# A change to a kernel

A Trainium2 kernel in Tile. Each change is traced through the code before it is run; then its result is given, and at the end why.

## The inputs

From the reference program:

~~~python
D_MODEL = 1024
BATCH = 1
SEQ = 256
DEPTH = 2
CTX_LEN = 256
GRID_W = 64
ATT_HEADS = 8
ATT_KV_HEADS = 2
ATT_GROUP = ATT_HEADS // ATT_KV_HEADS
ATT_HEAD_DIM = 64
WINDOW = 128
ATT_BLOCK = 128
BAND_SIDE = WINDOW // ATT_BLOCK
ROPE_BASE = 10000.0
ML_HEADS = 4
ML_DK = 64
ML_DV = 128
ML_CONV_W = 3
HG_HEADS = 4
HG_DK = 64
HG_DV = 128
CHUNK = 64
D_FF = ((8 * D_MODEL // 3 + 127) // 128) * 128
N_BRANCH = 3
N_SUB = 3
N_MOD = 3 * N_SUB
EPS = 1e-6
ATT_Q = ATT_HEADS * ATT_HEAD_DIM
ATT_KV = ATT_KV_HEADS * ATT_HEAD_DIM
ML_QK = ML_HEADS * ML_DK
ML_V = ML_HEADS * ML_DV
HG_K = HG_HEADS * HG_DK
HG_V = HG_HEADS * HG_DV
COLUMN_SIZES = (ATT_Q, ATT_KV, ATT_KV,
                ML_QK, ML_QK, ML_V, ML_V, 2 * ML_HEADS, 2 * ML_HEADS,
                HG_K, HG_K, HG_K, HG_V, HG_V,
                N_BRANCH * D_MODEL)
D_IN = sum(COLUMN_SIZES)
kernel_name = "hybrid_swa_mlstm_hgrn2_diffusion_block"
_drawn_inputs = setup_inputs
def setup_inputs(seed: int = 0) -> dict:
    key = jax.random.key(seed)
    ks = jax.random.split(key, 24)
    f32 = jnp.float32
    def nrm(k, shape, scale):
        return jax.random.normal(k, shape, f32) * scale
    return {
        "x": nrm(ks[0], (BATCH, SEQ, D_MODEL), 1.0),
        "c": nrm(ks[1], (BATCH, D_MODEL), 1.0),
        "ctx": nrm(ks[2], (BATCH, CTX_LEN, D_MODEL), 1.0),
        "c_ctx": nrm(ks[3], (D_MODEL,), 1.0),
        "w_ada": nrm(ks[4], (DEPTH, D_MODEL, N_MOD * D_MODEL), 0.5 * D_MODEL ** -0.5),
        "b_ada": nrm(ks[5], (DEPTH, N_MOD * D_MODEL), 0.02),
        "norm_pre": 1.0 + nrm(ks[6], (DEPTH, N_SUB, D_MODEL), 0.02),
        "norm_post": 1.0 + nrm(ks[7], (DEPTH, N_SUB, D_MODEL), 0.02),
        "ffn_w1": nrm(ks[8], (DEPTH, 2, D_MODEL, D_FF), D_MODEL ** -0.5),
        "ffn_w3": nrm(ks[9], (DEPTH, 2, D_MODEL, D_FF), D_MODEL ** -0.5),
        "ffn_w2": nrm(ks[10], (DEPTH, 2, D_FF, D_MODEL), D_FF ** -0.5),
        "w_in": nrm(ks[11], (DEPTH, D_MODEL, D_IN), D_MODEL ** -0.5),
        "att_sink": nrm(ks[12], (DEPTH, ATT_HEADS), 0.5),
        "ml_conv": nrm(ks[13], (DEPTH, ML_CONV_W, 2 * ML_QK), ML_CONV_W ** -0.5),
        "ml_f_bias": jnp.linspace(3.0, 6.0, ML_HEADS, dtype=f32) + nrm(ks[14], (DEPTH, 2, ML_HEADS), 0.1),
        "ml_norm": 1.0 + nrm(ks[15], (DEPTH, ML_V), 0.02),
        "hg_lb_logits": nrm(ks[16], (DEPTH, HG_K), 0.1),
        "hg_norm": 1.0 + nrm(ks[17], (DEPTH, HG_V), 0.02),
        "w_branch_att": nrm(ks[18], (DEPTH, ATT_Q, D_MODEL), ATT_Q ** -0.5),
        "w_branch_ml": nrm(ks[19], (DEPTH, ML_V, D_MODEL), ML_V ** -0.5),
        "w_branch_hg": nrm(ks[20], (DEPTH, HG_V, D_MODEL), HG_V ** -0.5),
        "w_out": nrm(ks[21], (DEPTH, D_MODEL, D_MODEL), D_MODEL ** -0.5),
    }
def setup_inputs(seed=0):
    import zlib
    import numpy as np
    out = dict(_drawn_inputs(seed))
    spreads = {}
    factors = {'norm_pre': 3.966,
     'norm_post': 5.436,
     'att_sink': 8.0,
     'ml_norm': 8.0,
     'hg_lb_logits': 8.0,
     'hg_norm': 8.0}
    for name, (base, spread) in spreads.items():
        noise = np.random.default_rng([zlib.crc32(name.encode()), seed]).standard_normal(out[name].shape)
        drawn = base * np.exp(spread * noise) if base else spread * noise
        out[name] = __import__('jax').numpy.asarray(drawn.astype(out[name].dtype))
    for name, factor in factors.items():
        out[name] = (out[name] * factor).astype(out[name].dtype)
    return out
~~~

## The kernel

This version passes the check below. Parts that the changes do not touch are left out, as marked.

~~~python
import numpy as np
import concourse.bacc as bacc
import concourse.bass as bass
import concourse.tile as tile
from concourse import mybir
from concourse.bass_utils import run_bass_kernel_spmd
F32 = mybir.dt.float32
F32R = mybir.dt.float32r
I32 = mybir.dt.int32
U8 = mybir.dt.uint8
AF = mybir.ActivationFunctionType
ALU = mybir.AluOpType
AX = mybir.AxisListType
PSUM = bass.MemoryType.PSUM
D = 1024
KD = 8
LX = 256
LC = 256
T = LC + LX
DFF = 2816
KF = DFF // 128
DEPTH = 2
EPS = 1e-6
GRID_W = 64
ROPE_BASE = 10000.0
OFF_AQ, OFF_AK, OFF_MQ, OFF_MV, OFF_MO = 0, 512, 768, 1280, 1792
OFF_GATE, OFF_HQ, OFF_HF, OFF_HI, OFF_HG, OFF_BR = 2304, 2320, 2576, 3088, 3600, 4112
C_ID, C_SEL, C_M = 0, 128, 130
NCONST = 386
R_MLN, R_HGN, R_CONV = 0, 8, 16
XS = (256, 512, 0)
CS = (0, 256, 1)
NSLAB = 30
NCAR = 18
NRAW, NHI = 3, 4
ACC, BX, MX = 3, 2, 3
def consts():
    cf = np.zeros((128, NCONST), np.float32)
    i = np.arange(128)
    cf[:, C_ID:C_ID + 128] = np.eye(128)
    cf[:, C_M:C_M + 128] = np.where(i[None, :] <= i[:, None], 0.0, -1e30)
    cf[:, C_M + 128:C_M + 256] = np.where(i[None, :] >= i[:, None], 0.0, -1e30)
    for s in range(2):
        cf[:, C_SEL + s] = (i % 32 == s)
    rows = LX // GRID_W
    row = np.repeat(np.arange(rows, dtype=np.float32), GRID_W)
    col = np.tile(np.arange(GRID_W, dtype=np.float32), rows)
    inv = (np.float32(ROPE_BASE) ** (-np.arange(16, dtype=np.float32) / np.float32(16))).astype(np.float32)
    dp = i % 64
    pos = np.where((dp < 32)[:, None], row[None, :], col[None, :]).astype(np.float32)
    ang = (pos * inv[dp % 16][:, None]).astype(np.float32)
    sgn = np.where(dp % 32 < 16, -1.0, 1.0)[:, None]
    cos = np.cos(ang.astype(np.float64)).astype(np.float32)
    sin = (np.sin(ang.astype(np.float64)) * sgn).astype(np.float32)
    rope = np.stack([cos * np.float32(0.125), sin * np.float32(0.125), cos, sin], axis=1).astype(np.float32)
    lv = np.zeros((128, 7, 128), np.float32)
    for n in range(7):
        h = 1 << n
        lv[:, n, :] = (i[:, None] // (2 * h) == i[None, :] // (2 * h)) & (i[:, None] // h != i[None, :] // h)
    return cf, lv, rope
def body(tc, I, out, dbg=None):
    nc = tc.nc
    with tc.tile_pool(name="cst", bufs=1) as cst, \
            tc.tile_pool(name="slab", bufs=NSLAB) as slabp, \
            tc.tile_pool(name="tmp", bufs=4) as tmpp, \
            tc.tile_pool(name="sm", bufs=8) as smp, \
            tc.tile_pool(name="stg", bufs=3) as stg, \
            tc.tile_pool(name="acc", bufs=ACC, space=PSUM) as accp, \
            tc.tile_pool(name="bx", bufs=BX, space=PSUM) as bxp, \
            tc.tile_pool(name="mx", bufs=MX, space=PSUM) as mxp:
        cnt = [0]
        def nm(p):
            cnt[0] += 1
            return f"{p}{cnt[0]}"
        def slab(dt=F32, shape=(128, 2, 512)):
            return slabp.tile(list(shape), dt, name=nm("s"), tag="s")
        def tmp(shape=(128, 512)):
            return tmpp.tile(list(shape), F32, name=nm("t"), tag="t")
        def tmb(shape=(128, 512)):
            return tmpp.tile(list(shape), F32, name=nm("u"), tag="u")
        def small(shape, dt=F32):
            return smp.tile(list(shape), dt, name=nm("m"), tag="m")
        def acc(shape=(128, 512)):
            return accp.tile(list(shape), F32, name=nm("a"), tag="a")
        def bx(shape=(128, 512)):
            return bxp.tile(list(shape), F32, name=nm("b"), tag="b")
        def mx(shape=(128, 512)):
            return mxp.tile(list(shape), F32, name=nm("x"), tag="x")
        def mark(label):
            if dbg is not None:
                dbg.append((label, nc.cur_bb.bb.instructions[-1].name))
        def cap(t, p0, np_, base, dims):
            v = t[p0:p0 + np_]
            return bass.AP(v.tensor, v.offset + base, [list(v.ap[0])] + [list(d) for d in dims])
        mm = nc.tensor.matmul
        V = nc.vector
        S = nc.scalar
        G = nc.gpsimd
        cf = cst.tile([128, C_M], F32, name="cf")
        nc.sync.dma_start(cf, I["cf"][:, 0:C_M])
        idr = cst.tile([128, 128], F32R, name="idr")
        mkr = cst.tile([128, 2, 128], F32R, name="mkr")
        lvm = cst.tile([128, 7, 128], U8, name="lvm")
        ident = cf[:, C_ID:C_ID + 128]
        ones = cst.tile([128, 1], F32, name="ones")
        V.memset(ones, 1.0)
        one1 = ones[:, 0:1]
        XT = cst.tile([128, KD, T], F32, name="XT")
        mods = [cst.tile([128, 72, 2], F32, name=f"mod{l}") for l in range(DEPTH)]
        nsink = cst.tile([128, DEPTH, 8], F32, name="nsink")
        fbias = cst.tile([64, DEPTH], F32, name="fbias")
        sc = cst.tile([128, KD, 32], F32, name="sc")
        lbc = cst.tile([128, 2, 2], F32, name="lbc")
        par = {}
        def rows_to_cols(parts, n, name, dma):
            t = tmp((128, 128))
            for r0, cnt_, src in parts:
                dma(t[r0:r0 + cnt_], src)
            ps = mx((128, n))
            nc.tensor.transpose(ps, t[:n, :], ident[:n, :n])
            c = cst.tile([128, n], F32, name=name)
            V.tensor_copy(c, ps)
            return c
        def setup_cond():
            c = rows_to_cols([(0, 8, I["c"].rearrange("b (k p) -> (b k) p", p=128)),
                              (8, 8, I["c_ctx"].rearrange("(k p) -> k p", p=128))], 16, "cc", nc.sync.dma_start)
            V.memset(sc, 0.0)
            S.activation(sc[:, :, 0:2], c.rearrange("p (s k) -> p k s", s=2), AF.Silu)
            par["b0"] = rows_to_cols([(0, 72, I["b_ada"][0].rearrange("(k p) -> k p", p=128))], 72, "pb0", nc.scalar.dma_start)
            par["pre"] = rows_to_cols([(0, 48, I["norm_pre"].rearrange("l s (k p) -> (l s k) p", p=128))], 48, "ppre",
                                      nc.scalar.dma_start)
        def setup_params():
            q = nc.gpsimd
            dma = q.dma_start
            par["post"] = rows_to_cols([(0, 48, I["norm_post"].rearrange("l s (k p) -> (l s k) p", p=128))], 48, "ppost", dma)
            par["b1"] = rows_to_cols([(0, 72, I["b_ada"][1].rearrange("(k p) -> k p", p=128))], 72, "pb1", dma)
            par["mix"] = rows_to_cols([(0, 8, I["ml_norm"].rearrange("l (k p) -> (l k) p", p=128)),
                                       (8, 8, I["hg_norm"].rearrange("l (k p) -> (l k) p", p=128)),
                                       (16, 24, I["ml_conv"].rearrange("l w (k p) -> (l w k) p", p=128)),
                                       (40, 4, I["hg_lb_logits"].rearrange("l (k p) -> (l k) p", p=128))], 44, "pmix", dma)
            lraw = slab(shape=(128, 7, 128))
            dma(lraw, I["lv"])
            V.tensor_copy(lvm, lraw)
            mraw = tmp((128, 256))
            dma(mraw, I["cf"][:, C_M:NCONST])
            V.tensor_copy(idr, ident)
            V.tensor_copy(mkr, mraw.rearrange("p (a b) -> p a b", a=2))
            for l in range(DEPTH):
                dma(nsink[:, l, :], I["att_sink"][l:l + 1, :].to_broadcast([128, 8]))
            V.tensor_scalar(nsink, nsink, -1.0, None, op0=ALU.mult)
            V.memset(fbias, 0.0)
            for l in range(DEPTH):
                for d in range(2):
                    dma(fbias[32 * d:32 * d + 4, l:l + 1], I["ml_f_bias"][l, d].rearrange("(h o) -> h o", o=1))
            lg = par["mix"][:, 40:44]
            a, b = lg[:, 0:2], lg[:, 2:4]
            m, ea, eb = small((128, 2)), small((128, 2)), small((128, 2))
            V.tensor_tensor(m, a, b, op=ALU.max)
            V.tensor_tensor(ea, a, m, op=ALU.subtract)
            V.tensor_tensor(eb, b, m, op=ALU.subtract)
            S.activation(ea, ea, AF.Exp)
            S.activation(eb, eb, AF.Exp)
            V.tensor_tensor(m, ea, eb, op=ALU.add)
            V.reciprocal(m, m)
            V.tensor_tensor(ea, ea, m, op=ALU.mult)
            V.tensor_tensor(eb, eb, m, op=ALU.mult)
            V.tensor_tensor(eb, ea, eb, op=ALU.add)
            V.tensor_tensor(lbc[:, 0, :], eb, ea, op=ALU.subtract)
            V.tensor_scalar(lbc[:, 1, :], lbc[:, 0, :], -1.0, 1.0, op0=ALU.mult, op1=ALU.add)
        def load_tokens():
            src = [I["ctx"][0, 0:128], I["ctx"][0, 128:256], I["x"][0, 0:128], I["x"][0, 128:256]]
            tiles = []
            for a in src:
                t = slab(shape=(128, 1024))
                nc.sync.dma_start(t, a)
                tiles.append(t)
            for d in range(KD):
                ps = acc()
                for b in range(4):
                    nc.tensor.transpose(ps[:, 128 * b:128 * b + 128], tiles[b][:, 128 * d:128 * d + 128], ident)
                if d % 2:
                    V.tensor_copy(XT[:, d, :], ps)
                else:
                    S.copy(XT[:, d, :], ps)
        def raw_load(src, nk, t=None):
            if t is None:
                t = stg.tile([128, 4, 256], F32, name=nm("raw"), tag="raw", bufs=NRAW)
            nc.sync.dma_start(t[:, :nk], src.rearrange("(k p) c -> p k c", p=128))
            return t
        def unit(src, nk, hold=False):
            res = []
            for b in range(0, nk, 4):
                n = min(4, nk - b)
                raw = raw_load(src[128 * b:128 * (b + n)], n)
                if hold:
                    hi, lo = slab(F32R, (128, 4, 256)), slab(F32R, (128, 4, 256))
                else:
                    hi = stg.tile([128, 4, 256], F32R, name=nm("wh"), tag="wh", bufs=NHI)
                    lo = stg.tile([128, 4, 256], F32R, name=nm("wl"), tag="wl", bufs=NHI)
                S.copy(hi[:, :n], raw[:, :n])
                V.tensor_tensor(lo[:, :n], raw[:, :n], hi[:, :n].bitcast(F32), op=ALU.subtract)
                res += [(hi[:, i], lo[:, i]) for i in range(n)]
            return res
        def mm3(ps, w, c0, h, a, b, first, last):
            n = len(w)
            for i in range(n):
                hi, lo = w[i]
                hi, lo = hi[:, c0:c0 + 128], lo[:, c0:c0 + 128]
                mm(ps, hi, h[i][:, 0, a:b], start=first and i == 0, stop=False)
                mm(ps, hi, h[i][:, 1, a:b], start=False, stop=False)
                mm(ps, lo, h[i][:, 0, a:b], start=False, stop=last and i == n - 1)
        def mod_unit(l, u):
            raw = [raw_load(I["w_ada"][l, 512 * i:512 * i + 512, 256 * u:256 * u + 256], 4) for i in range(2)]
            ps = mx((128, 256))
            for k in range(KD):
                j = 32 * (k % 4)
                mm(ps[j:j + 32, :], sc[:, k, :], raw[k // 4][:, k % 4, :], start=k < 4, stop=k >= 4, tile_position=(0, j))
            sb = tmp((128, 256))
            V.tensor_copy(sb, ps)
            p2 = mx((128, 2, 2))
            for i in range(2):
                mm(p2[:, i, :], sb[:, 128 * i:128 * i + 128], cf[:, C_SEL:C_SEL + 2], start=True, stop=True)
            V.tensor_tensor(mods[l][:, 2 * u:2 * u + 2, :], p2, par[f"b{l}"][:, 2 * u:2 * u + 2, None].to_broadcast([128, 2, 2]),
                            op=ALU.add)
        def gvec(name, r0, n):
            return par[name][:, r0:r0 + n, None].to_broadcast([128, n, 2])
        def pre_cols(l, j, d0, n):
            A = small((128, n, 2))
            V.scalar_tensor_tensor(A, mods[l][:, 24 * j + 8 + d0:24 * j + 8 + d0 + n, :], 1.0, gvec("pre", 8 * (3 * l + j) + d0, n),
                                   op0=ALU.add, op1=ALU.mult)
            return A
        def post_cols(l, j, w):
            g = small((128, 8, 2))
            V.scalar_tensor_tensor(g, mods[l][:, 24 * j + 16:24 * j + 24, :], w, gvec("post", 8 * (3 * l + j), 8),
                                   op0=ALU.mult, op1=ALU.mult)
            return g
        def rsqrt_cols(ps, n, scale):
            t, i1, y, b = small((128, n)), small((128, n), I32), small((128, n)), small((128, n))
            V.tensor_scalar(t, ps, scale, EPS, op0=ALU.mult, op1=ALU.add)
            V.tensor_scalar(i1, t.bitcast(I32), 1, None, op0=ALU.logical_shift_right)
            V.tensor_scalar(y.bitcast(I32), i1, -1.0, float(0x5F3759DF), op0=ALU.mult, op1=ALU.add)
            V.tensor_scalar(t, t, -0.5, None, op0=ALU.mult)
            for _ in range(3):
                V.tensor_tensor(b, y, y, op=ALU.mult)
                V.tensor_tensor(b, b, t, op=ALU.mult)
                V.scalar_tensor_tensor(y, b, 1.5, y, op0=ALU.add, op1=ALU.mult)
            return y
        def row_bcast(y, j0, nb, ps):
            for b in range(nb):
                mm(ps[:, 128 * b:128 * b + 128], y[:, j0 + b:j0 + b + 1].to_broadcast([128, 128]), ident, start=True, stop=True)
        def col_sums(ps, j0, sq, nb, first, last):
            for b in range(nb):
                mm(ps[:, j0 + b:j0 + b + 1], sq[:, 128 * b:128 * b + 128], one1, start=first and b == 0, stop=last and b == nb - 1)
        class Pre:
            def __init__(self, l, j):
                self.l, self.j = l, j
                self.h = [None] * KD
                self.A = None
            def chunk(self, d, A, st, r):
                lo, hi, s = st
                if self.h[d] is None:
                    self.h[d] = slab(F32R)
                h, B = self.h[d], mods[self.l][:, 24 * self.j + d, s:s + 1]
                u = tmp((128, 256))
                V.scalar_tensor_tensor(u, XT[:, d, lo:hi], A[:, s:s + 1], r, op0=ALU.mult, op1=ALU.mult)
                S.activation(h[:, 0, lo:hi], u, AF.Identity, bias=B, scale=1.0)
                V.scalar_tensor_tensor(h[:, 1, lo:hi], u, B, h[:, 0, lo:hi].bitcast(F32), op0=ALU.add, op1=ALU.subtract)
            def run(self, st, r):
                if self.A is None:
                    self.A = pre_cols(self.l, self.j, 0, KD)
                for d in range(KD):
                    self.chunk(d, self.A[:, d, :], st, r)
        def square_sum(dst, a, b, eng):
            S.activation(dst[:, a:b], XT[:, 0, a:b], AF.Square)
            for d in range(1, KD):
                q = tmp()
                S.activation(q[:, a:b], XT[:, d, a:b], AF.Square)
                eng.tensor_tensor(dst[:, a:b], dst[:, a:b], q[:, a:b], op=ALU.add)
        class Post:
            def __init__(self, l, j, w, streams):
                self.mk = (l, j, w)
                self.streams = streams
                self.cs = {}
            def begin(self, y, st):
                self.y = y
                self.aY, self.aG, self.aX, self.SX = st
                a, b = self.streams[0][0], self.streams[-1][1]
                square_sum(self.SX, a, b, G)
                R = smp.tile([128, KD, 2, 3], F32, name=nm("R"), tag="R", bufs=2)
                g = post_cols(*self.mk)
                V.memset(R[:, :, :, 0:1], 1.0)
                V.tensor_copy(R[:, :, :, 2], g)
                V.tensor_tensor(R[:, :, :, 1], g, g, op=ALU.mult)
                self.R = R
            def chunk(self, d, ps, sts):
                R = self.R
                y = self.y(d)
                a, b = sts[0][0], sts[-1][1]
                for lo, hi, s in sts:
                    S.activation(y[:, lo:hi], ps[:, lo:hi], AF.Copy, scale=R[:, d, s, 2:3])
                if d < 6:
                    qy, qg, qx = (self.aY, self.aG, self.aX) if d == 0 else (tmb(), tmp(), tmb())
                    S.activation(qy[:, a:b], ps[:, a:b], AF.Square)
                    for lo, hi, s in sts:
                        S.activation(qg[:, lo:hi], ps[:, lo:hi], AF.Square, scale=R[:, d, s, 2:3])
                    V.tensor_tensor(qx[:, a:b], XT[:, d, a:b], y[:, a:b], op=ALU.mult)
                    if d:
                        for acc_, q, e in ((self.aY, qy, V), (self.aG, qg, G), (self.aX, qx, G)):
                            e.tensor_tensor(acc_[:, a:b], acc_[:, a:b], q[:, a:b], op=ALU.add)
                    return
                for lo, hi, s in sts:
                    qy, qx = tmp((128, 256)), tmb((128, 256))
                    S.activation(qy, ps[:, lo:hi], AF.Square)
                    V.tensor_tensor(qx, ps[:, lo:hi], XT[:, d, lo:hi], op=ALU.mult)
                    if d == 6:
                        cs = self.cs[s] = mx((128, 2, 4))
                        for i, q in ((3, self.SX), (0, self.aY), (1, self.aG), (2, self.aX)):
                            for t in range(2):
                                mm(cs[:, t, i:i + 1], q[:, lo + 128 * t:lo + 128 * t + 128], one1, start=i == 3 and t == 0, stop=False)
                    cs = self.cs[s]
                    for t in range(2):
                        tk = slice(128 * t, 128 * t + 128)
                        mm(cs[:, t, 0:2], qy[:, tk], R[:, d, s, 0:2], start=False, stop=False)
                        mm(cs[:, t, 2:3], qx[:, tk], R[:, d, s, 2:3], start=False, stop=d == 7 and t == 1)
            def finish(self, st, pre):
                lo, hi, s = st
                t = small((128, 2, 4))
                V.tensor_scalar(t, self.cs[s], 1.0 / D, None, op0=ALU.mult)
                y1 = rsqrt_cols(t[:, :, 0], 2, 1.0)
                r = mx((128, 256))
                row_bcast(y1, 0, 2, r)
                if pre is not None:
                    m = small((128, 2))
                    V.tensor_tensor(m, t[:, :, 1], y1, op=ALU.mult)
                    V.scalar_tensor_tensor(m, t[:, :, 2], 2.0, m, op0=ALU.mult, op1=ALU.add)
                    V.tensor_tensor(m, m, y1, op=ALU.mult)
                    V.tensor_tensor(m, m, t[:, :, 3], op=ALU.add)
                    V.tensor_scalar(m, m, 0.0, None, op0=ALU.max)
                    y2 = rsqrt_cols(m, 2, 1.0)
                    r2 = mx((128, 256))
                    row_bcast(y2, 0, 2, r2)
                for d in range(KD):
                    yt = self.y(d)[:, lo:hi]
                    xt = XT[:, d, lo:hi]
                    V.tensor_tensor(yt, yt, r, op=ALU.mult)
                    V.tensor_tensor(xt, xt, yt, op=ALU.add)
                    if pre is not None:
                        if pre.A is None:
                            pre.A = pre_cols(pre.l, pre.j, 0, KD)
                        pre.chunk(d, pre.A[:, d, :], st, r2)
        fillers = []
        def fill(n=1):
            for _ in range(n):
                if fillers:
                    fillers.pop(0)()
        def passes(accs, h, sts):
            for lo, hi, _ in sts:
                grp = accs[:ACC]
                for i in range(KD):
                    for ps, w, c0 in grp:
                        mm3(ps[:, lo:hi], w[i:i + 1], c0, h[i:i + 1], lo, hi, i == 0, i == KD - 1)
                for ps, w, c0 in accs[ACC:]:
                    mm3(ps[:, lo:hi], w, c0, h, lo, hi, True, True)
        def ffn(l, f, h, post, streams, pre):
            a, b = streams[0][0], streams[-1][1]
            W1, W3, W2 = I["ffn_w1"][l, f], I["ffn_w3"][l, f], I["ffn_w2"][l, f]
            g = []
            def gate(p1, p3):
                t = tmb()
                S.activation(t[:, a:b], p1[:, a:b], AF.Silu)
                V.tensor_tensor(t[:, a:b], t[:, a:b], p3[:, a:b], op=ALU.mult)
                gt = slab(F32R)
                S.copy(gt[:, 0, a:b], t[:, a:b])
                V.tensor_tensor(gt[:, 1, a:b], t[:, a:b], gt[:, 0, a:b].bitcast(F32), op=ALU.subtract)
                g.append(gt)
            for gi in range(KF // 2):
                cols = slice(256 * gi, 256 * gi + 256)
                if gi == 0:
                    u1, u3 = unit(W1[:, cols], KD), unit(W3[:, cols], KD)
                    ps = [acc(), acc(), acc(), acc()]
                    passes([(ps[0], u1, 0), (ps[1], u1, 128), (ps[2], u3, 0), (ps[3], u3, 128)], h, streams)
                else:
                    u1 = unit(W1[:, cols], KD)
                    ps = [acc(), acc()]
                    for c in range(2):
                        mm3(ps[c][:, a:b], u1, 128 * c, h, a, b, True, True)
                    u3 = unit(W3[:, cols], KD)
                    ps += [acc(), acc()]
                    for c in range(2):
                        mm3(ps[2 + c][:, a:b], u3, 128 * c, h, a, b, True, True)
                for c in range(2):
                    gate(ps[c], ps[2 + c])
                fill(2)
            st = [slab(), slab()]
            ys = {}
            def ysl(d):
                if d // 2 not in ys:
                    ys[d // 2] = slab()
                return ys[d // 2][:, d % 2]
            for dg in range(4):
                cols = slice(256 * dg, 256 * dg + 256)
                if dg == 0:
                    post.begin(ysl, [st[i // 2][:, i % 2] for i in range(4)])
                ps = [acc(), acc()]
                groups = [streams] if dg < 3 else [[st] for st in streams]
                for sts in groups:
                    a, b = sts[0][0], sts[-1][1]
                    for k0 in range(0, KF, 8):
                        nk = min(8, KF - k0)
                        u2 = unit(W2[128 * k0:128 * (k0 + nk), cols], nk)
                        for c in range(2):
                            mm3(ps[c][:, a:b], u2, 128 * c, g[k0:k0 + nk], a, b, k0 == 0, k0 + nk == KF)
                    for c in range(2):
                        post.chunk(2 * dg + c, ps[c], sts)
                    if dg == 3:
                        post.finish(sts[0], pre)
                fill(2)
        def proj(Win, col0, n, h, a, b, cb):
            for u in range(n):
                w = unit(Win[:, col0 + 256 * u:col0 + 256 * u + 256], KD)
                for c in range(2):
                    ps = acc()
                    mm3(ps[:, a:b], w, 128 * c, h, a, b, True, True)
                    cb(2 * u + c, ps)
        def proj_tok(Win, col0, h, dst):
            for u in range(2):
                w = unit(Win[:, col0 + 256 * u:col0 + 256 * u + 256], KD)
                for t in range(4):
                    ps = acc((128, 256))
                    tk = slice(128 * t, 128 * t + 128)
                    for k in range(KD):
                        hi, lo = w[k]
                        mm(ps, h[k][:, 0, tk], hi, start=k == 0, stop=False)
                        mm(ps, h[k][:, 0, tk], lo, start=False, stop=False)
                        mm(ps, h[k][:, 1, tk], hi, start=False, stop=k == KD - 1)
                    S.copy(dst[t // 2][:, t % 2, 256 * u:256 * u + 256], ps)
        def split_to(dst, src):
            S.copy(dst[0], src)
            V.tensor_tensor(dst[1], src, dst[0].bitcast(F32), op=ALU.subtract)
        def readout(O, hds, gcol, res, a, b):
            n = (b - a) // 128
            cs = mx((128, 4 * len(hds)))
            for i, hd in enumerate(hds):
                t = tmp()
                S.activation(t[:, a:b], O[i][:, a:b], AF.Square)
                col_sums(cs, n * i, t[:, a:b], n, i == 0, i == len(hds) - 1)
                S.activation(res[hd][:, a:b], O[i][:, a:b], AF.Copy, scale=par["mix"][:, gcol + hd:gcol + hd + 1])
            y = rsqrt_cols(cs[:, :n * len(hds)], n * len(hds), 1.0 / 128)
            for i, hd in enumerate(hds):
                r = mx()
                row_bcast(y, n * i, n, r[:, a:b])
                V.tensor_tensor(res[hd][:, a:b], res[hd][:, a:b], r[:, a:b], op=ALU.mult)
        class Carriers:
            def __init__(self, n):
                self.t = [slab() for _ in range(n)]
                self.f4 = list(range(n))
                self.f2 = []
            def lowest(self):
                self.low = min(getattr(self, 'low', 99), len(self.f4))
            def a4(self):
                i = self.f4.pop(0)
                self.lowest()
                return (self.t[i], i, None)
            def a2(self):
                if not self.f2:
                    i = self.f4.pop(0)
                    self.f2 += [(i, 0), (i, 1)]
                i, k = self.f2.pop(0)
                return (self.t[i][:, k], i, k)
            def free(self, *hs):
                for _, i, k in hs:
                    if k is None:
                        self.f4.append(i)
                    elif (i, 1 - k) in self.f2:
                        self.f2.remove((i, 1 - k))
                        self.f4.append(i)
                    else:
                        self.f2.append((i, k))
        def r32(t):
            return t.bitcast(F32R)
        def mix(l, h, post, need_c, pre):
            streams = [CS, XS] if need_c else [XS]
            a, b = streams[0][0], 512
            st0 = 0 if need_c else 1
            nst = 2 - st0
            Win = I["w_in"][l]
            C = Carriers(NCAR)
            FBh, KSh, QPh, HVh = ([C.a4(), C.a4()] for _ in range(4))
            Fb, KS, QP, HV = ([t[0] for t in x] for x in (FBh, KSh, QPh, HVh))
            def cb_hf(i, ps):
                d, ci = i // 2, i % 2
                f, k = Fb[ci][:, 1 - d, :], KS[ci][:, d, :]
                S.activation(f, ps, AF.Sigmoid)
                S.activation(k, ps, AF.Sigmoid, scale=-1.0)
                if l > 0:
                    lb, om = lbc[:, 0, ci:ci + 1], lbc[:, 1, ci:ci + 1]
                    V.tensor_scalar(f, f, om, lb, op0=ALU.mult, op1=ALU.add)
                    V.tensor_scalar(k, k, om, None, op0=ALU.mult)
            us = [unit(Win[:, OFF_HF + 256 * u:OFF_HF + 256 * u + 256], KD) for u in range(2)]
            ps = [acc() for _ in range(4)]
            passes([(ps[i], us[i // 2], 128 * (i % 2)) for i in range(4)], h, [CS, XS])
            for i in range(4):
                cb_hf(i, ps[i])
            hqs = [C.a2(), C.a2()]
            def cb_hq(i, ps):
                t, q = tmb(), hqs[i][0]
                S.activation(t[:, a:b], ps[:, a:b], AF.Sigmoid)
                V.scalar_tensor_tensor(q[:, a:b], ps[:, a:b], 0.125, t[:, a:b], op0=ALU.mult, op1=ALU.mult)
                for d in range(2):
                    V.tensor_tensor(QP[i][:, d, a:b], q[:, a:b], Fb[i][:, d, a:b], op=ALU.mult)
            proj(Win, OFF_HQ, 1, h, a, b, cb_hq)
            proj_tok(Win, OFF_HI, h, HV)
            resh = [C.a4(), C.a4()]
            res_hg = [resh[i // 2][0][:, i % 2] for i in range(4)]
            def hgrn(ci):
# ... lines 516 to 518 left out
                A, ACX = [Ah[0][0], Ah[1][0]], Ah[2][0]
                kch = [C.a2(), C.a2()]
                tot = Fb[ci]
                def level(kt, qap, n):
                    for e in range(2):
                        ps = (bx if e else mx)((128, 4, 128))
                        for bk in range(2 * st0, 4):
                            mm(ps[:, bk, :], kt[64 * e:64 * e + 64, 128 * bk:128 * bk + 128], qap(e, bk), start=True, stop=True)
                        src = ps.rearrange("p (s k) c -> p s k c", s=2)[:, st0:2]
                        dst = cap(A[e], 0, 128, 512 * st0, [[512, nst], [384, 2], [1, 128]])
                        if n is None:
                            S.copy(dst, src)
                        else:
                            V.copy_predicated(dst, lvm[:, n, None, None, :].to_broadcast([128, nst, 2, 128]), src)
                kd = kch[1][0]
                G.tensor_tensor(kd[:, a:b], ks[:, 0, a:b], ks[:, 1, a:b], op=ALU.add)
                level(kd, lambda e, bk: q[64 * e:64 * e + 64, 128 * bk:128 * bk + 128], None)
                for n in range(9):
                    hh = 1 << n
                    nb = 512 // hh
                    if n < 7:
                        kc = kch[n % 2][0]
                        S.copy(cap(kc, 0, 128, a, [[2 * hh, (b - a) // (2 * hh)], [hh, 2], [1, hh]]),
                               cap(ks, 0, 128, a, [[2 * hh, (b - a) // (2 * hh)], [512 + hh, 2], [1, hh]]))
                        level(kc, lambda e, bk: cap(qp, 64 * e, 64, 128 * bk, [[2 * hh, 64 // hh], [512 + hh, 2], [1, hh]]), n)
# ... lines 544 to 561 left out
                    if n < 8:
# ... lines 563 to 572 left out
                        t2 = smp.tile([128, 2, nb // 2], F32, name=nm("tot"), tag=f"tot{n}", bufs=2 if n > 2 else 1) if n else tmp((128, 2, 256))
# ... lines 574 to 576 left out
                O = []
# ... lines 578 to 592 left out
            MQ, MK = MQh[0], MKh[0]
            for ci in range(2):
                mark(f"hgrn{l}")
                O = hgrn(ci)
# ... lines 597 to 619 left out
            MV = [t[0] for t in MVh]
# ... lines 621 to 649 left out
            o32b = ones[32:64, 0:1].to_broadcast([32, 256])
            def scans(dst, src, op1):
                V.tensor_tensor_scan(dst[0:32], o32, src[0:32], 0.0, ALU.mult, op1)
                V.tensor_tensor_scan(dst[32:64, 255::-1], o32b, src[32:64, 255::-1], 0.0, ALU.mult, op1)
                V.tensor_tensor_scan(dst[32:64, 511:255:-1], o32b, src[32:64, 511:255:-1], dst[32:64, 0:1], ALU.mult, op1)
# ... lines 655 to 666 left out
            mcol = smp.tile([128, 2, 4, 2, 4], F32, name=nm("mcol"), tag="mcol", bufs=1)
# ... lines 668 to 673 left out
            RNG = {2: ((0, 384), (0, 512)), 3: ((0, 512), (128, 512)), 0: ((0, 128), (0, 256)), 1: ((0, 256), (128, 256))}
            DIAG = {2: 0, 3: 384, 0: 0, 1: 128}
            POS = (2, 0, 1, 3)
            BKS = (2, 3) + ((0, 1) if need_c else ())
# ... lines 678 to 759 left out
            for hd in range(4):
                mark(f"mlstm{l}")
                O = mlstm(hd)
                readout([O], [hd], R_MLN + 4 * l, res_ml, a, b)
            C.free(MQh, MKh, *MVh)
            Y = [t[0] for t in Yh]
# ... lines 766 to 768 left out
                def put(i, v):
                    rs[i] = slab(F32R)
                    split_to((rs[i][:, 0, a:b], rs[i][:, 1, a:b]), v)
# ... lines 772 to 775 left out
                    def cb_gate(i, ps):
                        t = tmb()
                        S.activation(t[:, a:b], ps[:, a:b], AF.Sigmoid)
                        if silu:
                            V.tensor_tensor(t[:, a:b], t[:, a:b], ps[:, a:b], op=ALU.mult)
                        V.tensor_tensor(t[:, a:b], t[:, a:b], res[i][:, a:b], op=ALU.mult)
                        put(i, t[:, a:b])
# ... lines 783 to 785 left out
                    def cb_br(i, ps):
                        S.activation(sg[i][:, a:b], ps[:, a:b], AF.Sigmoid)
# ... lines 788 to 807 left out
            AQ, AKK = [t[0] for t in AQh], AKh[0]
            AV = AVh[0].rearrange("p (b c) -> p b c", b=4)
            rtab = rth[0].rearrange("p a (b c) -> p (a b) c", b=2)
            nc.sync.dma_start(rtab, I["rope"])
            def rope(dst, ps, lo, n):
                x, t = tmb((128, 256)), tmb((128, 256))
                cs_, sn_ = rtab[:, 2 * n, :], rtab[:, 2 * n + 1, :]
                S.copy(x, ps[:, 256:512])
                V.stream_shuffle(t, x, [(i + 16) % 32 for i in range(32)])
                V.tensor_tensor(x, x, cs_, op=ALU.mult)
                V.tensor_tensor(t, t, sn_, op=ALU.mult)
                V.tensor_tensor(dst[:, 256:512], x, t, op=ALU.add)
                if lo == 0:
                    S.activation(dst[:, 0:256], ps[:, 0:256], AF.Copy, scale=0.125 if n == 0 else 1.0)
# ... lines 822 to 840 left out
            def attention(j):
                o = mx()
                for e in range(2):
# ... lines 844 to 879 left out
                    for bk in range(b0, 4):
                        t = pr[bk]
                        V.tensor_scalar(t, t, rs[:, bk:bk + 1], None, op0=ALU.mult)
                        n = 4 if bk >= 2 else 2
                        pt = mx((128, n, 128))
                        for s in range(n):
                            nc.tensor.transpose(pt[:, s, :], t[:, 128 * s:128 * s + 128], ident)
                        S.copy((PTx if bk >= 2 else PTc)[:, :, 128 * (bk % 2):128 * (bk % 2) + 128], pt)
                    gc = slice(64 * g, 64 * g + 64)
                    tp = (0, 64 * e)
                    if need_c:
                        for s in range(2):
                            mm(o[p0, 0:256], AV[:, s, gc], PTc[:, s, :], start=s == 0, stop=s == 1, tile_position=tp)
                    for s in range(4):
                        mm(o[p0, 256:512], AV[:, s, gc], PTx[:, s, :], start=s == 0, stop=s == 3, tile_position=tp)
                    C.free(*ph, *pth)
                S.copy(res_at[j][:, a:b], o[:, a:b])
            mark(f"att{l}")
            for j in range(4):
                attention(j)
            C.free(*AQh, AKh, AVh)
            mark(f"GBml{l}")
            gate_branch(1, 1, OFF_MO, False, res_ml, resm, "w_branch_ml")
            mark(f"GBat{l}")
            gate_branch(2, 0, None, False, res_at, resa, "w_branch_att")
            mark(f"wout{l}")
            sth = [C.a4(), C.a4()]
            post.begin(lambda d: Y[d // 2][:, d % 2], [sth[i // 2][0][:, i % 2] for i in range(4)])
            ws = []
            for dg in range(4):
                ws.append(unit(I["w_out"][l][:, 256 * dg:256 * dg + 256], KD, dg > 0 and need_c))
                if dg == 0 or not need_c:
                    for c in range(2):
                        ps = acc()
                        mm3(ps[:, a:b], ws[dg], 128 * c, yh, a, b, True, True)
                        post.chunk(2 * dg + c, ps, streams)
            for st in streams:
                if need_c:
                    for dg in range(1, 4):
                        for c in range(2):
                            ps = acc()
                            mm3(ps[:, st[0]:st[1]], ws[dg], 128 * c, yh, st[0], st[1], True, True)
                            post.chunk(2 * dg + c, ps, [st])
                post.finish(st, pre)
        mark("setup")
        setup_cond()
        load_tokens()
        both = [CS, XS]
        pre = Pre(0, 0)
        sx = tmb()
        square_sum(sx, 0, 512, V)
        cs0 = mx((128, 4))
        col_sums(cs0, 0, sx, 4, True, True)
        y0 = rsqrt_cols(cs0, 4, 1.0 / D)
        rr0 = mx()
        row_bcast(y0, 0, 4, rr0)
        mark("mod0")
        for u in range(4):
            mod_unit(0, u)
            mod_unit(0, 4 + u)
            A = pre_cols(0, 0, 2 * u, 2)
            for i in range(2):
                for st in both:
                    pre.chunk(2 * u + i, A[:, i, :], st, rr0[:, st[0]:st[1]])
        setup_params()
        fillers += [(lambda u=u: mod_unit(0, u)) for u in range(8, 36)]
        fillers += [(lambda u=u: mod_unit(1, u)) for u in range(36)]
        for l in range(DEPTH):
            last = l == DEPTH - 1
            sts = [XS] if last else both
            mark(f"F0_{l}")
            pm = Pre(l, 1)
            ffn(l, 0, pre.h, Post(l, 0, 0.5, both), both, pm)
            mark(f"hgproj{l}")
            pf = Pre(l, 2)
            mix(l, pm.h, Post(l, 1, 1.0, sts), not last, pf)
            mark(f"F1_{l}")
            pre = Pre(l + 1, 0) if not last else None
            ffn(l, 1, pf.h, Post(l, 2, 0.5, sts), sts, pre)
        for t in range(2):
            o = slab(shape=(128, 1024))
            for g in range(2):
                ps = mx()
                for d in range(4):
                    nc.tensor.transpose(ps[:, 128 * d:128 * d + 128], XT[:, 4 * g + d, 256 + 128 * t:384 + 128 * t], ident)
                V.tensor_copy(o[:, 512 * g:512 * g + 512], ps)
            nc.sync.dma_start(out[0, 128 * t:128 * t + 128], o)
def kernel(**inputs):
    arrays = {k: np.asarray(v) for k, v in inputs.items()}
    arrays["cf"], arrays["lv"], arrays["rope"] = consts()
    nc = bacc.Bacc("TRN2", target_bir_lowering=False, num_devices=1)
    io = {k: nc.dram_tensor(f"in_{k}_dram", v.shape, mybir.dt.from_np(v.dtype), kind="ExternalInput").ap() for k, v in arrays.items()}
    out = nc.dram_tensor("out_0_dram", (1, LX, D), F32, kind="ExternalOutput").ap()
    with tile.TileContext(nc) as tc:
        body(tc, io, out)
    r = run_bass_kernel_spmd(nc, [{f"in_{k}_dram": v for k, v in arrays.items()}], core_ids=[0])
    return np.asarray(r.results[0]["out_0_dram"]).reshape(1, LX, D)
~~~

## The check

Each version is built for the chip and then run in the instruction-level simulator with its race detector on. The run must end, and the outputs must be finite and agree with the reference within bounds. A version can fail by a data race, a semaphore race, a deadlock, NaN or inf, wrong values, a read of memory that it has not written, or a refusal by the build. The simulator fills memory that was never written with NaN and refuses most reads of bytes that still belong to an earlier tile. Tile gives a tile its slot at its first write; tiles of one tag take their slots in the order in which the code first writes them, while other ready work may be reordered; a deadlock over slots is found when the kernel is built.

## Change 1, to the kernel above

~~~diff
--- before.py
+++ after.py
@@ -31,7 +31,7 @@
 XS = (256, 512, 0)
 CS = (0, 256, 1)
 NSLAB = 30
-NCAR = 18
+NCAR = 19
 NRAW, NHI = 3, 4
 ACC, BX, MX = 3, 2, 3
 def consts():
~~~

### Trace

1. The diff has one hunk: `NCAR = 18` becomes `NCAR = 19`. It reaches `C = Carriers(NCAR)` in `mix`, hence `self.t = [slab() for _ in range(n)]` and `self.f4 = list(range(n))`. The buffers are pool `slab`, tag `"s"`, `bufs=NSLAB` = 30, 4096 bytes per partition per slot. No shape, PSUM tag, semaphore or engine is altered, and SBUF size stays the same because `NSLAB` is unchanged.

2. Can indices go wrong? `a4` pops from the front of `f4`, `free` appends to its end, and `a2` splits one carrier in halves. The list now starts 0..18. Each index addresses a real tile of `self.t`, so nothing is out of bounds. One more carrier also cannot make `pop(0)` find an empty list where 18 sufficed.

3. Is carrier 18 ever written, given that a tile takes its slot only at its first write? First pops in `mix`: `FBh, KSh, QPh, HVh` take 0..7, `hqs` takes carrier 8 as two halves, and `resh` takes 9 and 10. In `hgrn(0)`, three `Ah` carriers and the `kch` pair follow. Freed carriers go behind 18, so `hgrn(1)` pops 17 and 18 before any old index is reused. Some of those allocations are left out, but the queue order puts 18 ahead of every recycled carrier. The extra carrier therefore takes a real slot.

4. Can it share a slot with a dead carrier? All uses of a carrier index are uses of one tile, so its slot goes back only after the last use in the whole of `mix`. Attention has 4 × 2 = 8 trips, each ending in `C.free(*ph, *pth)`. It holds four `pr` blocks plus `PTx` and `PTc`. `PTx` covers four key blocks by 256 columns, a full carrier, and the probabilities fill about two more. Eight such trips are well over 19 pops, so the ring passes every free carrier through attention. Before attention, all 19 remain live.

5. Which other `"s"` tiles are live then? `h` is `pm.h`, eight tiles from `if self.h[d] is None: self.h[d] = slab(F32R)`. `h` feeds the gate projections, including `gate_branch(1, 1, OFF_MO, ...)` and the branch gates after attention, so all eight stay live. Inside `gate_branch`, `put` runs `rs[i] = slab(F32R)` for i = 0..3, since a branch has 512 = 4 × 128 rows.

6. Sum before the change: 8 (`h`) + 18 (carriers) + 4 (`rs`) = 30, exactly `NSLAB`. After: 8 + 19 + 4 = 31. The body of `gate_branch` and its first call, for the HGRN branch, are partly left out. Printed calls use slots 1 and 2 of the mixed outputs after attention, so the remaining branch appears to come in the omitted lines before it.

7. Does the fourth `rs` only wait a while? `rs[3]` needs a returned slot. `rs[0..2]` return only after the last branch matmul reading them, and each output column block contracts over all four `rs`, so those matmuls need `rs[3]`. `h` returns only after later gate projections. Carriers return only after attention or the `w_out` stage.

8. Could reordered later work free a slot? Later projections go through `unit`, whose `wh` and `wl` tags have `NHI` = 4 buffers handed out in code order. The branch weights, one such buffer per column block, hold theirs until their matmuls finish, and these wait for `rs[3]`. Later units therefore queue behind them, the attention projections and the remaining uses of `h` cannot run, and the cycle has no outside exit.

9. Is an over-full count harmless elsewhere? The FFN holds 8 `h` + 22 gate tiles = 30, without carriers, so it is unaffected. At `w_out` with `need_c`, 8 `yh`, 12 held weight tiles, 4 `Y`, 2 sums and 8 next `h` exceed 30. There the waiting tiles are the next `h`, and the stream `XS` matmuls write no new `"s"` tile before they release `ws`. That over-commitment drains, unlike the one in step 7.

10. Data hazards: Tile orders recycled carriers by their accesses, and the added carrier is written by whichever stage pops it. Every pop gets a carrier that its user fills, so no value changes from the rotation itself. Nothing printed suggests NaN or wrong values before scheduling ends.

11. Weighing: the shortage of one slot in `gate_branch` is a matter of lifetimes, not of timing, and would be met while the build assigns slots. The unseen part is where the first branch call stands and which carriers it holds. The forecast is a deadlock over tag `"s"`, found when the kernel is built.

Verdict before the run: it deadlocks (chance of passing: 10 in 100).

### Result

The version deadlocked.

~~~text
DeadlockException: Deadlock detected!
Tile R2254_13912 (needed by I-13915, InstMemset from kernel.py::291) is waiting for a slot of tag 'R' of pool 'sm' (bufs=2); all of that tag's slots are held by R1322_8096, R1787_10888.
Tile s977_5992 (needed by I-5993, InstTensorCopy from kernel.py::438) is waiting for a slot of tag 's' of pool 'slab' (bufs=30); all of that tag's slots are held by s600_3486, s602_3493, s604_3500, s606_3507, s608_3514, s610_3521, s612_3528, s614_3535, s669_3869, s670_3870, s671_3871, s672_3872, s673_3873, s674_3874, s675_3875, s676_3876, s677_3877, s678_3878, s679_3879, s680_3880, s681_3881, s682_3882, s683_3883, s684_3884, s685_3885, s686_3886, s687_3887, s962_5884, s965_5916, s974_5960.
Tile t1319_8087 (needed by I-8088, InstActivation from kernel.py::277) is waiting for a slot of tag 't' of pool 'tmp' (bufs=4); all of that tag's slots are held by t1315_8075, t1316_8078, t1317_8081, t1318_8084.
Tile a1006_6167 (needed by I-6168, InstMatmult from kernel.py::209) is waiting for a slot of tag 'a' of pool 'acc' (bufs=3); all of that tag's slots are held by a1002_6135, a991_6067, a992_6081.
Tile u994_6096 (needed by I-6160, InstActivation from kernel.py::787) is waiting for a slot of tag 'u' of pool 'tmp' (bufs=4); all of that tag's slots are held by u976_5988, u978_5995, u979_5996, u993_6095.
Tile wh1019_6263 (needed by I-6265, InstTensorCopy from kernel.py::200) is waiting for a slot of tag 'wh' of pool 'stg' (bufs=4); all of that tag's slots are held by wh1004_6163, wh1011_6199, wh1014_6205, wh989_6063.
Tile raw1033_6361 (needed by I-6362, InstDMACopy from kernel.py::188) is waiting for a slot of tag 'raw' of pool 'stg' (bufs=3); all of that tag's slots are held by raw1018_6261, raw1025_6297, raw1028_6303.
If the tiles on a line above must be live at the same time, raise bufs= for their tag or give some of them another tag.
  line 973, in kernel: with tile.TileContext(nc) as tc:
~~~

## Trying a fix

Steps 6 and 7 found this: at line 438 `s977` finds tag `s` full, 30 slots held by eight `h`, carriers `s669` to `s687` and three `rs`. A repair supplies slot 31; its 4096 bytes come from tag `raw`, because printed tiles already nearly fill SBUF.

~~~diff
--- before.py
+++ after.py
@@ -31,7 +31,7 @@
 XS = (256, 512, 0)
 CS = (0, 256, 1)
-NSLAB = 30
+NSLAB = 31
 NCAR = 19
-NRAW, NHI = 3, 4
+NRAW, NHI = 2, 4
 ACC, BX, MX = 3, 2, 3
 def consts():
~~~

With 31 slots, 19 carriers leave the same 12 for `h`, `rs` and held weights as 18 of 30 did, so the fourth `rs` fits. One `raw` buffer is exactly 4096 bytes, so the SBUF total is unchanged. The new risk is tag `raw`: `mod_unit` holds two at once, which two slots still cover, and `unit` consumes each in turn. Only a left-out user holding three would deadlock, which seems unlikely. Chance of passing: 88 in 100.

The patched version passed the check.

The run confirms that tag `s` with 31 slots holds the nineteen carriers and that two `raw` buffers suffice; it was a simulator run, not one on a chip. The patch cures the fault for the check and keeps the whole change. It gives up one `raw` buffer, so fewer weight loads can be in flight. Whether SBUF would have refused the slot without that cut was not run alone. That the three slots belong to `rs` rests partly on left-out lines.

## Why change 1 failed

The rule that decides the case is slot lifetime, as the message states it: a tag is stuck when live tiles hold all of its slots and none of them can be released until the waiting tile is written. `self.t` is made once and `C.free` returns an index to `f4`, not a slot to the pool, so a carrier between two users still occupies its place. Before the change the sum was exactly `NSLAB`, with no slot to spare.

On a chip. The build stops while the instructions are being ordered, so no program exists and nothing reaches a chip.

The trace in hindsight. The forecast was right, and step 6 decided it. Steps 3, 4, 6, 7, 9 and 10 rested partly on left-out lines of `mix`, `hgrn`, `mlstm`, `attention` and `gate_branch`; the eight `yh` of step 9 are among them. The message settles step 3's doubt, since the nineteenth carrier holds a slot, and it agrees with step 8's queue on `wh`. The ids make step 6's early first call likely. Step 9's over-commitment at `w_out`, 8 + 12 + 4 + 2 + 8 = 34, still exceeds the 31 slots of the patched version, which passed, so it drains there as that step said.

To carry over. When a change raises the number of tiles that a hand-made free list keeps for a whole phase, add every other tile of that tag that must be live with them and compare the sum with `bufs`. A free into such a list gives no pool slot back.
